# A change to a kernel

A Trainium2 kernel in raw Bass. Each change is traced through the code before it is run; then its result is given, and at the end why.

## The inputs

From the reference program:

~~~python
D_MODEL = 1024
BATCH = 1
SEQ = 256
DEPTH = 2
N_EVEN = (DEPTH + 1) // 2
N_ODD = DEPTH // 2
QBLK = 128
EPS = 1e-6
MASK_VALUE = -1e30
A_WIDTH = D_MODEL // 2
A_HEAD_DIM = 64
A_HEADS = A_WIDTH // (2 * A_HEAD_DIM)
B_WIDTH = D_MODEL - A_WIDTH
POOL_WINDOWS = (2, 4, 8, 16)
B_GROUPS = len(POOL_WINDOWS)
B_GROUP_DIM = B_WIDTH // B_GROUPS
AB_IN = 3 * A_WIDTH + B_WIDTH
C_HEAD_DIM = 64
C_Q_HEADS = D_MODEL // C_HEAD_DIM
C_KV_HEADS = 2
C_GROUP = C_Q_HEADS // C_KV_HEADS
C_WINDOW = 128
C_IN = (C_Q_HEADS + 2 * C_KV_HEADS) * C_HEAD_DIM
D_FF = 2816
CONV_W = 3
DEPTH_2 = 1
CHUNK = 64
D_CONV = 512
CONV_WIDTH = 31
N_HEADS = 8
HEAD_DIM = 64
D_ATTN = N_HEADS * HEAD_DIM
D_MIX = D_CONV + D_ATTN
Q_BLOCK = 128
N_IN = 2 * D_CONV + 3 * D_ATTN + N_HEADS
_drawn_inputs = setup_inputs
def setup_inputs(seed=0):
    out = dict(first_inputs(seed))
    for name, value in second_inputs(seed + 1).items():
        if name != "x":
            out[name + "_2"] = value
    return out
def setup_inputs(seed=0):
    import zlib
    import numpy as np
    out = dict(_drawn_inputs(seed))
    spreads = {}
    factors = {'a_q_norm': 4.709,
     'a_k_norm': 6.053,
     'a_sub_norm': 4.323,
     'c_norm': 7.127,
     'c_q_norm': 8.0,
     'c_k_norm': 8.0,
     'f_norm': 3.123,
     'f_conv_b': 3.071,
     'ffn1_norm_2': 3.961,
     'conv_b_2': 3.643,
     'conv_ln_b_2': 27.436,
     'out_norm_conv_2': 18.201,
     'out_norm_attn_2': 17.165,
     'ffn2_norm_2': 5.096,
     'c_sinks': 8.0,
     'mix_norm_2': 3.588,
     'conv_ln_g_2': 5.511}
    for name, (base, spread) in spreads.items():
        noise = np.random.default_rng([zlib.crc32(name.encode()), seed]).standard_normal(out[name].shape)
        drawn = base * np.exp(spread * noise) if base else spread * noise
        out[name] = __import__('jax').numpy.asarray(drawn.astype(out[name].dtype))
    for name, factor in factors.items():
        out[name] = (out[name] * factor).astype(out[name].dtype)
    return out
~~~

## The kernel

This version passes the check below. Parts that the changes do not touch are left out, as marked.

~~~python
from contextlib import ExitStack
import numpy as np
from concourse import mybir
ALU = mybir.AluOpType
ACT = mybir.ActivationFunctionType
F32 = mybir.dt.float32
F32R = mybir.dt.float32r
P = 128
S = 256
DT = 8
FT = 22
NR = 3
# ... lines 13 to 19 left out
for _n, _w in (("c_norm", 8), ("f_norm0", 8), ("f_norm1", 8), ("ffn1_norm", 8), ("mix_norm", 8),
               ("ffn2_norm", 8), ("a_q", 1), ("a_k", 1), ("a_sub", 1), ("b_scale", 4), ("c_q", 1), ("c_k", 1),
# ... lines 22 to 27 left out
CST = {"ones": (0, 128), "ident": (128, 128), "blk": (256, 128), "mask": (384, 256), "sel": (640, 18)}
NCST = 658
def chunk_plan():
    plan = []
    def project(w, *firsts):
        for a, b in firsts:
            plan.append(("in", w, a, b))
# ... lines 35 to 37 left out
    def ffn(up, down):
        for p in range(FT // 2):
            project(up, (256 * p, 256 * p + 128), (2816 + 256 * p, 2816 + 256 * p + 128))
        rows(down, *range(FT // 2))
    project("ab_w_in", *[(128 * i, 512 + 128 * i) for i in (1, 0, 2, 3)])
# ... lines 43 to 51 stand in the diff
    project("w_in", (128, 640), (256, 768), (0, 512), (384, 896))
    plan.append(("heads", "w_in", 2560))
    project("w_in", (1024, 1536), (1152, 1664), (1280, 1792), (2048, 2176), (1408, 1920), (2304, 2432))
    rows("w_out", 2, 3, 0, 1)
    ffn("ffn2_w13", "ffn2_w2")
# ... lines 57 to 59 left out
class Steps:
    def __init__(self, sem):
        self.sem, self.n = sem, 0
    def up(self):
        self.n += 1
        return self.sem, 1
# ... lines 66 to 71 left out
L0, F0, L1, F1, F2, MIX, F3 = range(7)
# ... lines 73 to 75 left out
FIRST = {L0: 0, F0: 12, L1: 45, F1: 54, F2: 87, MIX: 120, F3: 135}
UNIT = {L0: 0, L1: 4, MIX: 12}
# ... lines 78 to 83 left out
BASE = {L0: 0, F0: 0, L1: 4, F1: 4, F2: 0, MIX: 4, F3: 4}
GAIN = {F0: "f_norm0", L1: "c_norm", F1: "f_norm1", F2: "ffn1_norm", MIX: "mix_norm", F3: "ffn2_norm"}
SCALE = {L0: 1.0, F0: 1.0, L1: 1.0, F1: 1.0, F2: 0.5, MIX: 1.0}
SUMS = {L0: 2, F0: 6, L1: 9, F1: 13, F2: 17, MIX: 20, F3: 24}
L0_M = place(4, 6, 0, 5, 1, 7, 2, 3)
L0_MM = place(0, 2, 1, 3)
G_AT = {L0: 0, F0: 8, L1: 0, F1: 16, F2: 28, MIX: 0, F3: 0}
A_AT = {F0: 16, F1: 24, F2: 4, F3: 0}
# ... lines 92 to 98 stand in the diff
MIX_GLU = place(1, 2, 0, 3)
LEAD = 4
EARLY = 20
MIX_M = place(4, 5, 6, 7, 0, 1, 2, 3)
POOL_TAPS = place(*[(0, j) for j in range(31)], *[(3, j) for j in range(EARLY, 31)])
# ... lines 104 to 106 left out
def low_done(i):
    return 4 if i == 0 else i + 5
def program(nc, x, wst, par_d, cst_d, bias_a_d, bias_c_d, invcnt_d, wgroup_d, fin_d, out):
    ctx = ExitStack()
    with ctx:
        def sb(name, shape, dt=F32, where=ctx):
            return where.enter_context(nc.sbuf_tensor(name, shape, dt))
        def sem(name):
            return ctx.enter_context(nc.semaphore(name))
        psum = ctx.enter_context(nc.psum_tensor("psum", [P, 8, 512], F32))
        bank = [psum[:, i, :] for i in range(8)]
# ... lines 118 to 122 left out
        gain_x = sb("gain_x", [P, DT + DT * S])
        X = gain_x[:, DT:].rearrange("p (a b) -> p a b", a=DT)
        G2room = sb("G2room", [P, DT * 2 * S + 32], F32R)
        def normed(ph):
            a = G2room[:, G_AT[ph]:G_AT[ph] + DT * 2 * S]
            return a.rearrange("p (t a s) -> p t a s", t=DT, a=2)
        cst = sb("cst", [P, NCST])
        par = sb("par", [P, NPAR])
        with ExitStack() as reg:
            bias = sb("bias", [P, 16 * S], F32, reg)
        sb("below_LR", [P, 8 * S])
        LR = sb("LR", [P, DT, S], F32R)
        R = sb("R", [P, S])
        Rt = sb("Rt", [P, S])
        rcol = sb("rcol", [P, 2])
        sq = sb("sq", [P, 2, 512])
        acc = sb("acc", [P, 512])
        eps = sb("eps", [P, 1])
# ... lines 141 to 155 left out
        with ExitStack() as reg:
# ... lines 157 to 159 left out
            QK = sb("QK", [P, 9, S], F32, reg)
            QR = sb("QR", [P, 2, 512], F32, reg)
            Vt = sb("Vt", [P, 2, 512], F32, reg)
# ... lines 163 to 165 left out
            Y = sb("Y", [P, 4, S], F32, reg)
            Ob = sb("Ob", [P, 4, S], F32, reg)
# ... lines 168 to 182 left out
        def col(name, i=0):
            return par[:, PAR[name][0] + i:PAR[name][0] + i + 1]
        def f(ap):
            return ap.bitcast(F32)
        def two(ap):
            return ap.rearrange("p (a b) -> p a b", a=2)
        def Rb():
            return R[:, :].unsqueeze(1).broadcast_to([P, 2, S])
        ident, ones, blk, mask = C("ident"), C("ones"), C("blk"), C("mask")
# ... lines 192 to 194 left out
        cs = [slice(h * 512, h * 512 + 512) for h in range(2)]
        s_par, s_cst, s_ones = sem("s_par"), sem("s_cst"), sem("s_ones")
        s_xin = [sem(f"s_xin{j}") for j in range(4)]
        s_w0 = [sem(f"s_w0_{j}") for j in range(4)]
        s_w1 = [sem(f"s_w1_{j}") for j in range(2)]
        s_ba, s_wg, s_ic, s_bc, s_fin = sem("s_ba"), sem("s_wg"), sem("s_ic"), sem("s_bc"), sem("s_fin")
        s_raw = [sem(f"s_raw{i}") for i in range(NR)]
        s_out = sem("s_out")
        s_hi, s_lo, s_used = sem("s_hi"), sem("s_lo"), sem("s_used")
        s_acc, s_x, s_ghi, s_glo = sem("s_acc"), sem("s_x"), sem("s_ghi"), sem("s_glo")
        s_sq, s_sum, s_nrm, s_rt, s_R, s_Rlog = (sem(n) for n in ("s_sq", "s_sum", "s_nrm", "s_rt", "s_R", "s_Rlog"))
        s_col, s_rcol = sem("s_col"), sem("s_rcol")
        s_ev, s_t2, s_tap, s_silu = sem("s_ev"), sem("s_t2"), sem("s_tap"), sem("s_silu")
        s_side, s_cr = sem("s_side"), sem("s_cr")
        s_yn, s_nhi, s_nlo = sem("s_yn"), sem("s_nhi"), sem("s_nlo")
        s_mul, s_ahi, s_alo, s_pad = sem("s_mul"), sem("s_ahi"), sem("s_alo"), sem("s_pad")
        s_qn, s_qsq, s_blk, s_qln, s_qrs, s_qk = (sem(n) for n in ("s_qn", "s_qsq", "s_blk", "s_qln", "s_qrs", "s_qk"))
        s_sc, s_bias, s_mx, s_exp, s_prob, s_rec, s_prob2 = (
            sem(n) for n in ("s_sc", "s_bias", "s_mx", "s_exp", "s_prob", "s_rec", "s_prob_mix"))
        s_ta, s_tb, s_pt0, s_pta, s_ptb, s_ptb2, s_pv, s_vt = (
            sem(n) for n in ("s_ta", "s_tb", "s_pt_l0", "s_pta", "s_ptb", "s_ptb_mix", "s_pv", "s_vt"))
        s_m0, s_m1, s_m2, s_mhi = sem("s_m_l0"), sem("s_m_l1"), sem("s_m_mix"), sem("s_mhi")
# ... lines 217 to 224 stand in the diff
            sem(n) for n in ("s_fz", "s_fm", "s_f1", "s_fd", "s_tz", "s_cum1", "s_lr0", "s_cum", "s_lr"))
        s_o2, s_n, s_nln, s_nr = sem("s_o2"), sem("s_n"), sem("s_nln"), sem("s_nr")
        s_xs, s_xc, s_xq, s_xln, s_xr, s_xm, s_xsi, s_xq2 = (
            sem(n) for n in ("s_xs", "s_xc", "s_xq", "s_xln", "s_xr", "s_xm", "s_xsi", "s_xq2"))
        s_on2, s_mh2 = sem("s_on2"), sem("s_mh2")
        s_xt, s_xtc, s_last, s_lsq, s_lf, s_lr2, s_sqa = (
            sem(n) for n in ("s_xt", "s_xtc", "s_last", "s_lsq", "s_lf", "s_lr2", "s_sqa"))
        s_vec, s_sca, s_poo = sem("s_vec"), sem("s_sca"), sem("s_poo")
# ... lines 233 to 240 left out
        def _(sp):
            for j in range(4):
                ws = slice(512 * j + (DT if j else 0), 512 * j + DT + 512)
                sp.dma_start(gain_x[:, ws], x[:, ws]).then_inc(s_xin[j], 16)
            sp.dma_start(cst[:, 0:128], cst_d[:, 0:128]).then_inc(s_ones, 16)
            for j in range(2):
                ws = slice(1024 * j, 1024 * j + 1024)
# ... lines 248 to 250 left out
            for i in range(3, NCH):
                if i == FIRST[F0] + 9:
                    sp.wait_ge(s_nlo, 2)
                    sp.dma_start(bias[:, :], bias_c_d).then_inc(s_bc, 16)
# ... lines 255 to 257 left out
                sp.wait_ge(s_lo, low_done(i - NR))
# ... lines 259 to 262 left out
                if i == 4:
                    sp.dma_start(bias[:, 0:4 * S], bias_a_d).then_inc(s_ba, 16)
                if i == 5:
                    sp.dma_start(wgroup, two(wgroup_d)).then_inc(s_wg, 16)
# ... lines 267 to 272 left out
        def _(pe):
            def mm(o, a, b, start, stop):
                return pe.matmul(o, a, b, start=start, stop=stop, skip_group_check=True)
            def three(o, lh, ll, rh, rl, first, last):
                mm(o, lh, rh, first, False)
                mm(o, lh, rl, False, False)
                return mm(o, ll, rh, False, last)
            def weights(i, k):
                return (v.rearrange("p (k n) -> p k n", k=k) for v in halves(i))
            def half(b, i, h, ph=None, G=None):
                h3, l3 = weights(i, DT)
                if G is None:
                    G = normed(phase_of(i))
                if h == 0 and i > 1:
                    pe.wait_ge(s_lo, low_done(i))
                for n in range(2):
                    for k in range(4 * h, 4 * h + 4):
                        if n == 0 and ph is not None:
                            pe.wait_ge(s_glo, 8 * ph + k + 1)
                        if n == 0 and i == 1 and k % 4 == 0:
                            pe.wait_ge(s_lo, 5 + k // 4)
                        ws = slice(n * P, n * P + P)
                        last = three(bank[b][:, n * S:n * S + S], h3[:, k, ws], l3[:, k, ws], G[:, k, 0, :], G[:, k, 1, :],
                                     k == 0 and n == 0, k == DT - 1)
                if h == 1:
                    last.then_inc(s_used, 1)
            def first_chunk(b):
                h3, l3 = weights(0, DT)
                G = normed(L0)
                for j in range(4):
                    for n in range(2):
                        ws = slice(n * P, n * P + P)
                        for k in (2 * j, 2 * j + 1):
                            if n == 0:
                                pe.wait_ge(s_glo, k + 1)
                                pe.wait_ge(s_lo, j + 1)
                            last = three(bank[b][:, n * S:n * S + S], h3[:, k, ws], l3[:, k, ws], G[:, k, 0, :], G[:, k, 1, :],
                                         k == 0 and n == 0, k == DT - 1)
                last.then_inc(s_used, 1)
            def wide(b, i, h, ph=None, conv=None):
                h3, l3 = weights(i, DT)
                G = normed(phase_of(i))
                if h == 0:
                    pe.wait_ge(s_lo, low_done(i))
                for n in range(2):
                    for k in range(4 * h, 4 * h + 4):
# ... lines 319 to 322 left out
                        ws = slice(n * P, n * P + P)
                        mm(bank[b + n], h3[:, k, ws], G[:, k, :, :].rearrange("p a s -> p (a s)"), k == 0, False)
                        last = mm(bank[b + n][:, 0:S], l3[:, k, ws], G[:, k, 0, :], False, k == DT - 1)
                if h == 1:
                    last.then_inc(s_used, 1)
            def tokens_first(b, i):
                h3, l3 = weights(i, DT)
                G = normed(phase_of(i))
                pe.wait_ge(s_lo, low_done(i))
                for t in range(2):
                    for k in range(DT):
                        xs = slice(t * P, t * P + P)
                        last = three(bank[b][:, t * S:t * S + S], G[:, k, 0, xs], G[:, k, 1, xs], h3[:, k, :], l3[:, k, :],
                                     k == 0, k == DT - 1)
                last.then_inc(s_used, 1)
            def norm_sum(ph, by_log):
                if ph == L0:
                    pe.wait_ge(s_sqa, 1)
                    pe.wait_ge(s_ones, 16)
                else:
                    pe.wait_ge(s_sum, SUMS[ph])
                    pe.wait_ge(s_x, 4 * ph)
                if by_log:
                    mm(bank[at(ph, 3)][:, 0:S], ones, acc[:, 0:S], True, False)
                    mm(bank[at(ph, 3)][:, 0:S], ones, acc[:, S:512], False, True).then_inc(s_nrm, 1)
# ... lines 348 to 356 stand in the diff
                pe.wait_ge(s_lo, low_done(i))
                halves = 1 if tokens_out else 2
                def one(kk, b, h):
                    k = 2 * j + kk
                    if tokens_out:
                        xs, ws = slice(b // 2 * P, b // 2 * P + P), slice(b % 2 * 512, b % 2 * 512 + 512)
                        return three(bank[at(ph, b)][:, :], hi[:, k, xs], lo[:, k, xs], h3[:, kk, ws], l3[:, kk, ws],
                                     first and kk == 0, last and kk == 1)
                    ws = slice((2 * b + h) * P, (2 * b + h) * P + P)
                    return three(bank[at(ph, b)][:, h * S:h * S + S], h3[:, kk, ws], l3[:, kk, ws], hi[:, k, :], lo[:, k, :],
# ... lines 367 to 383 left out
                done.then_inc(s_used, 1)
            def down_wide(ph, i, j, ready, free):
                A = A2room[:, A_AT[ph]:A_AT[ph] + FT * 2 * S].rearrange("p (t c) -> p t c", t=FT)
                h3, l3 = weights(i, 2)
                pe.wait_ge(s_lo, low_done(i))
# ... lines 389 to 400 left out
                if j < FP - 1:
                    done.then_inc(s_used, 1)
# ... lines 403 to 509 left out
            def l0():
# ... lines 511 to 538 left out
                def mix_groups(g, b):
                    pe.wait_ge(s_pool, g + 1)
                    wg = wgroup[:, g // 2, (g % 2) * P:(g % 2) * P + P]
                    mm(bank[b][:, 0:S], wg, UP[:, g, 16:272], True, True).then_inc(s_mm, 1)
                def tiles_ready(k):
                    pe.wait_ge(s_m0, L0_M[k])
                def out_free(b):
# ... lines 546 to 549 left out
                    else:
                        pe.wait_ge(s_rcol, 1)
# ... lines 552 to 589 left out
                pe.wait_ge(s_vt, 1)
# ... lines 591 to 593 left out
                pe.wait_ge(s_vt, 2)
# ... lines 595 to 610 left out
            def l1():
                u0 = UNIT[L1]
                def score(i, banks):
                    pe.wait_ge(s_qk, 4 + i // 2 + 1)
                    if i == 0:
                        pe.wait_ge(s_k, 1)
                    elif i == 4:
# ... lines 618 to 620 left out
                    scores(u0 + i, QK[:, i, :], QK[:, 8, :], banks)
                def turn(i):
                    def frees7():
                        if i == 0:
                            pe.wait_ge(s_qn, 6)
                        else:
                            pe.wait_ge(s_pta, i)
                    def frees6():
                        if 0 < i < 3:
                            pe.wait_ge(s_ptb, i)
                        elif i:
                            pe.wait_ge(s_m1, i)
                    pe.wait_ge(s_prob, u0 + i + 1)
                    turn_two(i % NB, frees7, frees6)
                def value(i):
                    pe.wait_ge(s_pta, i + 1)
                    pe.wait_ge(s_ptb, i + 1)
                    if i == 0:
                        pe.wait_ge(s_kln, 1)
                        pe.wait_ge(s_vt, 3)
                    elif i == 1:
# ... lines 642 to 645 left out
                def out_free(b):
                    if b < 2:
                        pe.wait_ge(s_bias, 4 * (u0 + 4))
                    elif b == 2:
                        pe.wait_ge(s_qln, 8)
                    else:
# ... lines 652 to 681 stand in the diff
                blocks(5, 6)
                score(1, (4, 5))
                half(0, c0 + 3, 1)
                pe.wait_ge(s_qn, 5)
                half(1, c0 + 4, 0)
# ... lines 687 to 690 left out
                half(1, c0 + 4, 1)
# ... lines 692 to 717 left out
            def mix():
                u0 = UNIT[MIX]
                c0 = FIRST[MIX]
                def score(i):
# ... lines 722 to 725 left out
                    scores(u0 + i, QK[:, 2 * i, :], QK[:, 2 * i + 1, :], (4, 5), (LR[:, 2 * i, :], LR[:, 2 * i + 1, :]))
# ... lines 727 to 736 left out
                            pe.wait_ge(s_ptb2, i)
                    pe.wait_ge(s_prob2, i + 1)
                    turn_two(i % NB, frees7, frees6)
                def value(i):
                    pe.wait_ge(s_pta, 8 + i + 1)
# ... lines 742 to 748 stand in the diff
                def tiles_ready(k):
                    pe.wait_ge(s_m2, MIX_M[k])
                def out_free(b):
                    if b < 2:
                        pe.wait_ge(s_bias, 4 * (u0 + 4))
                    elif b == 2:
# ... lines 755 to 759 left out
                def forget():
                    h3, l3 = weights(c0 + 4, DT)
                    G = normed(MIX)
                    pe.wait_ge(s_lo, low_done(c0 + 4))
                    for k in range(DT):
                        last = three(bank[2][:, 0:S], h3[:, k, :], l3[:, k, :], G[:, k, 0, :], G[:, k, 1, :], k == 0, k == DT - 1)
                    last.then_inc(s_used, 1)
                def sum_tile(b, tile, n, done):
                    last = mm(bank[b][:, 0:S], ones, tile, n == 0, n == 3)
                    if n == 3:
                        last.then_inc(done, 1)
                def conv_sum(n, i):
# ... lines 772 to 777 left out
                    if n == 0:
                        pe.wait_ge(s_vt, 5)
                    sum_tile(1, Y[:, i, :], n, s_xs)
                def var_sum(n):
                    pe.wait_ge(s_xq, n + 1)
                    if n == 0:
                        pe.wait_ge(s_vt, 5)
# ... lines 785 to 793 left out
                pe.wait_ge(s_x, 4 * F2 + 1)
                half(1, c0, 0, MIX)
                half(3, c0 + 1, 0)
                half(1, c0, 1, MIX)
                norm_sum(MIX, True)
# ... lines 799 to 805 stand in the diff
                half(1, c0 + 3, 0)
                half(1, c0 + 3, 1)
                forget()
                half(3, c0 + 5, 1)
                pe.wait_ge(s_ga, MIX_E[0])
                half(0, c0 + 6, 0)
                half(0, c0 + 6, 1)
                pe.wait_ge(s_ga, MIX_E[3])
                half(1, c0 + 7, 0)
                score(0)
                half(1, c0 + 7, 1)
# ... lines 817 to 822 left out
                half(1, c0 + 9, 0)
                half(1, c0 + 9, 1)
                pe.wait_ge(s_vt, 4)
# ... lines 826 to 861 left out
            def ffn1_free(b):
                if b in (4, 5):
                    pe.wait_ge(s_bias, 4 * (UNIT[L1] + 8))
# ... lines 865 to 885 left out
        def _(act):
# ... lines 887 to 889 left out
            def copy(o, i):
                return act.activation(o, i, ACT.Copy)
# ... lines 892 to 918 left out
            def ffn(ph):
# ... lines 920 to 929 left out
                def side(p, e):
                    act.wait_ge(s_used, USED[c0 + 2 * p + e])
# ... lines 932 to 939 left out
                    copy(o, psum[:, b:b + 2, S:512]).then_inc(s_side, 1)
                def normal_high(h):
                    act.wait_ge(s_yn, 2 * n + h + 1)
                    ks = slice(4 * h, 4 * h + 4)
                    copy(normed(ph)[:, ks, 0, :], Yn[:, ks, :]).then_inc(s_nhi, 1)
                def a_high(p):
                    act.wait_ge(s_mul, FP * n + p + 1)
                    copy(activations(ph)[0][:, 2 * p:2 * p + 2, :], Ab[:, p % 2, :, :]).then_inc(s_ahi, 1)
                for p in range(FP):
# ... lines 949 to 956 left out
                    if p == 0 and conv is not None:
                        table()
                        act.wait_ge(s_nrm, ph + 1)
                        act.activation(Rt[:, :], bank[at(ph, 3)][:, 0:S], ACT.Ln, bias=eps[:, 0:1], scale=1.0 / 1024).then_inc(s_rt, 1)
                        act.wait_ge(s_rt, ph + 1)
                        act.activation(R[:, :], Rt[:, :], ACT.Exp, scale=-0.5).then_inc(s_R, 1)
                    elif p == 0:
                        act.wait_ge(s_nrm, ph + 1)
                        act.activation(Rt[:, :], bank[at(ph, 3)][:, 0:S], ACT.Sqrt, bias=eps[:, 0:1], scale=1.0 / 1024).then_inc(s_rt, 1)
                    if conv is not None:
# ... lines 967 to 972 left out
                        for e in range(4):
# ... lines 974 to 978 left out
                            act.activation(Cb[:, p % 2, e, :], Hb[:, p % 2, e, 2:S + 2], ACT.Identity,
                                           scale=col(f"conv{conv}", 2 * 44 + ch), bias=col(f"convb{conv}", ch)).then_inc(s_t2, 1)
# ... lines 981 to 988 left out
                for j in range(AHEAD[ph]):
                    if c0 + 25 + j < NCH:
                        high(c0 + 25 + j)
                    if ph == F3 and j == 0:
                        for t in range(2):
                            for h in range(2):
                                act.wait_ge(s_xt, 2 * t + h + 1)
                                copy(xt_ap[:, t, cs[h]], bank[at(F3, 4 + 2 * t + h)]).then_inc(s_xtc, 1)
            def q_square(u):
# ... lines 998 to 1000 left out
                act.activation(sq[:, u % 2, :], QR[:, u % 2, :], ACT.Square).then_inc(s_qsq, 1)
            def q_factor(u, b):
                act.wait_ge(s_blk, u + 1)
                act.activation(sq[:, u % 2, :], bank[b][:, :], ACT.Ln, bias=eps[:, 0:1], scale=1.0 / 64).then_inc(s_qln, 1)
                act.wait_ge(s_qln, u + 1)
                act.activation(sq[:, u % 2, :], sq[:, u % 2, :], ACT.Exp, scale=-0.5).then_inc(s_qrs, 1)
            def exps(n, e):
                act.wait_ge(s_mx, n + 1)
                for m in range(2):
                    for qb, (c0, c1, nk) in enumerate(SPANS):
                        k_ = 2 * m + qb
                        last = act.activation(Pb[:, e, m, c0:c1], Pb[:, e, m, c0:c1], ACT.Exp,
# ... lines 1013 to 1019 stand in the diff
                last.then_inc(s_vt, 1)
            def first():
                for j in range(4):
                    ws = slice(512 * j, 512 * j + 512)
                    act.dma_start(raw[:, 0, ws], wst[0][:, ws]).then_inc(s_w0[j], 16)
                table()
                for j in range(4):
                    ws = slice(512 * j, 512 * j + 512)
                    act.wait_ge(s_xin[j], 16)
                    act.activation(normed(L0)[:, 2 * j, 0, :], X[:, 2 * j, :], ACT.Copy, scale=gain_x[:, 2 * j:2 * j + 1]).then_inc(s_ghi, 1)
                    act.wait_ge(s_w0[j], 16)
                    copy(whi[:, 0, ws], raw[:, 0, ws]).then_inc(s_hi, 1)
                    act.activation(normed(L0)[:, 2 * j + 1, 0, :], X[:, 2 * j + 1, :], ACT.Copy, scale=gain_x[:, 2 * j + 1:2 * j + 2]).then_inc(s_ghi, 1)
                def square(j, o):
                    act.activation(two(o), X[:, 2 * j:2 * j + 2, :], ACT.Square).then_inc(s_sq, 1)
                square(0, sq[:, 0, :])
                for j in range(2):
                    ws = slice(1024 * j, 1024 * j + 1024)
                    act.wait_ge(s_w1[j], 16)
                    copy(whi[:, 1, ws], raw[:, 1, ws]).then_inc(s_hi, 1)
# ... lines 1040 to 1044 left out
            def l0():
                def turned(i):
# ... lines 1047 to 1049 left out
                    copy(PT[:, i % 2, 0, :], bank[2][:, 0:384]).then_inc(s_pt0, 1)
                def take(i):
                    act.wait_ge(s_pv, i + 1)
                    copy(Ob[:, i, :], bank[6][:, 0:S])
                    act.activation(Y[:, i, :], bank[6][:, 0:S], ACT.Square).then_inc(s_o, 1)
                def out(i):
                    act.wait_ge(s_z, i + 1)
                    act.activation(Y[:, i, :], bank[7][:, 0:S], ACT.Ln, bias=eps[:, 0:1], scale=1.0 / 128).then_inc(s_zln, 1)
                    act.wait_ge(s_zln, i + 1)
                    act.activation(Y[:, i, :], Y[:, i, :], ACT.Exp, scale=-0.5).then_inc(s_zr, 1)
                    act.wait_ge(s_on, i + 1)
                    copy(Mhi[:, i, :], Ob[:, i, :]).then_inc(s_mhi, 1)
                def group(g, b):
                    act.wait_ge(s_mm, L0_MM[g])
                    act.activation(Mhi[:, 4 + g, :], bank[b][:, 0:S], ACT.Copy, scale=col("b_scale", g)).then_inc(s_mmhi, 1)
# ... lines 1065 to 1069 left out
                act.activation(lamt[:, 2:4], lamt[:, 0:2], ACT.Exp).then_inc(s_lexp, 1)
# ... lines 1071 to 1088 left out
                act.wait_ge(s_used, USED[L0_CHUNK["v0"]])
# ... lines 1090 to 1092 left out
                act.wait_ge(s_used, USED[L0_CHUNK["v1"]])
# ... lines 1094 to 1099 left out
                take(2)
# ... lines 1101 to 1103 left out
                take(3)
# ... lines 1105 to 1111 left out
            def l1():
                u0 = UNIT[L1]
                def exps_sink(i):
                    exps(u0 + i, i % NB)
                    act.wait_ge(s_sd, i + 1)
                    act.activation(st[:, i % NB, 16:20], st[:, i % NB, 12:16], ACT.Exp).then_inc(s_sink, 1)
                def turned(i):
                    act.wait_ge(s_ta, i + 1)
                    if i >= 2:
                        act.wait_ge(s_pv, u0 + i - 1)
                    copy(PT[:, i % 2, :, :].rearrange("p m k -> p (m k)")[:, 0:512], bank[3][:, :]).then_inc(s_pta, 1)
# ... lines 1123 to 1146 stand in the diff
                exps_sink(0)
                exps_sink(1)
                q_square(6)
                q_factor(6, 6)
                exps_sink(2)
# ... lines 1152 to 1179 left out
            def mix():
# ... lines 1181 to 1188 left out
                def products(i, a, b):
                    for j in range(a, b):
# ... lines 1191 to 1196 left out
                        act.activation(PR[:, q % 4, :], UP[:, i, j:j + S], ACT.Copy, scale=col("conv_w", 4 * j + i)).then_inc(s_prod, 1)
# ... lines 1198 to 1206 left out
                def turned(i):
# ... lines 1208 to 1211 left out
                    copy(tflat[:, 0:512], bank[3][:, :]).then_inc(s_pta, 1)
                    act.wait_ge(s_tb, u0 + i + 1)
                    copy(tflat[:, 512:768], bank[2][:, S:512]).then_inc(s_ptb2, 1)
                def out(i):
# ... lines 1216 to 1220 left out
                    act.activation(T[:, i, 0:S], bank[7][:, 0:S], ACT.Square).then_inc(s_o2, 1)
                def forget_log():
                    act.wait_ge(s_fz, 1)
                    act.activation(w1, z, ACT.Abs, bias=col("forget_b")).then_inc(*own.up())
                    act.wait_ge(s_sca, own.n)
                    act.activation(w1, w1, ACT.Exp, scale=-1.0).then_inc(*own.up())
                    act.wait_ge(s_sca, own.n)
                    act.activation(w1, w1, ACT.Ln, bias=ones[:, 0:1]).then_inc(s_f1, 1)
                def forget_copy():
                    act.wait_ge(s_cum1, 1)
                    copy(LR[:, 0, :], w1).then_inc(s_lr0, 1)
# ... lines 1232 to 1366 left out
        def _(dve):
            own = Steps(s_vec)
            def TT(o, a, b, op):
                return dve.tensor_tensor(o, a, b, op)
            def TS1(o, a, s1, op):
                return dve.tensor_scalar(o, a, s1, None, op)
            def STT(o, a, s, b, op0, op1):
                return dve.scalar_tensor_tensor(o, a, s, b, op0, op1)
# ... lines 1375 to 1378 left out
            def residual(ph):
                nxt = ph + 1
                def add(j):
                    xs, b = X[:, 2 * j:2 * j + 2, :], at(ph, 2 * j)
# ... lines 1383 to 1389 left out
                def lows(j):
                    for n in (2 * j, 2 * j + 1):
                        dve.wait_ge(s_ghi, 8 * nxt + n + 1)
                        g = unscaled(nxt)
                        STT(g[:, n, 1, :], X[:, n, :], col(GAIN[nxt], n), f(g[:, n, 0, :]), ALU.mult, ALU.subtract).then_inc(s_glo, 1)
# ... lines 1395 to 1399 left out
            def ffn(ph):
# ... lines 1401 to 1407 left out
                def normal_low(h):
                    dve.wait_ge(s_nhi, 2 * n + h + 1)
                    ks = slice(4 * h, 4 * h + 4)
                    TT(normed(ph)[:, ks, 1, :], Yn[:, ks, :], f(normed(ph)[:, ks, 0, :]), ALU.subtract).then_inc(s_nlo, 1)
# ... lines 1412 to 1422 left out
                for p in range(FP):
# ... lines 1424 to 1432 left out
                    elif p == 0:
                        dve.wait_ge(s_rt, ph + 1)
                        dve.reciprocal(R[:, :], Rt[:, :]).then_inc(s_R, 1)
                    for e in range(2):
# ... lines 1437 to 1440 left out
                        elif conv is not None:
                            dve.wait_ge(s_used, USED[c0 + 2 * p + e])
                            TT(Hb[:, b, 2 * e:2 * e + 2, 2:S + 2], two(bank[at(ph, 2 * p + e)][:, :]), Rb(), ALU.mult).then_inc(s_ev, 1)
# ... lines 1444 to 1447 left out
                    if conv is None:
# ... lines 1449 to 1451 left out
                        TT(Cb[:, b, :, :], Cb[:, b, :, :], R[:, :].unsqueeze(1).broadcast_to([P, 4, S]), ALU.mult).then_inc(s_cr, 1)
# ... lines 1453 to 1462 left out
            def q_take(u, b, i, n):
                e = u % 2
                dve.wait_ge(s_used, USED[i])
                if u % 4 == 0:
                    dve.wait_ge(s_Rlog, n)
                if u % 4 >= 2:
                    dve.wait_ge(s_qk, u - 1)
                TT(two(QR[:, e, :]), two(bank[b][:, :]), Rb(), ALU.mult).then_inc(s_qn, 1)
            def q_scale(u, *dst):
                e = u % 2
                dve.wait_ge(s_qrs, u + 1)
                for h, (g, d) in enumerate(dst):
                    last = STT(d, QR[:, e, h * S:h * S + S], g, sq[:, e, h * S:h * S + S], ALU.mult, ALU.mult)
# ... lines 1476 to 1482 stand in the diff
                    for qb, (c0, c1, nk) in enumerate(SPANS):
                        dve.tensor_tensor_reduce(Pb[:, e, m, c0:c1], bank[banks[m]][:, c0:c1], bias_of(m)[:, S - nk:S], 1.0, init_of(m),
                                                 ALU.add, ALU.max, st[:, e, 2 * m + qb:2 * m + qb + 1]).then_inc(s_bias, 1)
                dve.wait_ge(s_bias, 4 * n + 4)
                TS1(st[:, e, 4:8], st[:, e, 0:4], -1.0, ALU.mult).then_inc(s_mx, 1)
            def first():
                dve.memset(eps[:, :], EPS).then_inc(s_eps, 1)
                for j in range(4):
                    ws = slice(512 * j, 512 * j + 512)
                    def low_half(n):
                        dve.wait_ge(s_ghi, n + 1)
                        STT(normed(L0)[:, n, 1, :], X[:, n, :], gain_x[:, n:n + 1], f(normed(L0)[:, n, 0, :]), ALU.mult, ALU.subtract).then_inc(s_glo, 1)
# ... lines 1495 to 1497 left out
                    TT(wlo[:, 0, ws], raw[:, 0, ws], f(whi[:, 0, ws]), ALU.subtract).then_inc(s_lo, 1)
                    low_half(2 * j + 1)
                for j in range(2):
                    ws = slice(1024 * j, 1024 * j + 1024)
                    dve.wait_ge(s_hi, 5 + j)
                    TT(wlo[:, 1, ws], raw[:, 1, ws], f(whi[:, 1, ws]), ALU.subtract).then_inc(s_lo, 1)
# ... lines 1504 to 1506 left out
            def l0():
                banks = (4, 5, 6, 4)
                def take(i):
                    q_take(i, banks[i], L0_CHUNK[f"q{i}"], 1)
                def scale(i):
                    if i == 0:
                        dve.wait_ge(s_gsc, 1)
                    q_scale(i, (gsc[:, 0:1], QK[:, 2 * i, :]), (col("a_k"), QK[:, 2 * i + 1, :]))
# ... lines 1515 to 1536 left out
                def gains():
# ... lines 1538 to 1540 left out
                    TS1(gsc[:, 2:3], col("a_sub"), 0.8, ALU.mult).then_inc(s_gsc, 1)
# ... lines 1542 to 1551 left out
                def take_u(c):
                    dve.wait_ge(s_used, USED[L0_CHUNK[f"u{c}"]])
                    if c == 0:
                        dve.wait_ge(s_upz, 1)
                    TT(UP[:, 2 * c:2 * c + 2, 16:272], two(bank[(5, 4)[c]][:, :]), Rb(), ALU.mult).then_inc(s_u, 1)
                def group(g, b):
                    dve.wait_ge(s_mmhi, L0_MM[g])
                    STT(Mlo[:, 4 + g, :], bank[b][:, 0:S], col("b_scale", g), f(Mhi[:, 4 + g, :]), ALU.mult, ALU.subtract).then_inc(s_m0, 1)
                def out(i):
                    dve.wait_ge(s_zr, i + 1)
                    STT(Ob[:, i, :], Ob[:, i, :], gsc[:, 2:3], Y[:, i, :], ALU.mult, ALU.mult).then_inc(s_on, 1)
                    dve.wait_ge(s_mhi, i + 1)
                    TT(Mlo[:, i, :], Ob[:, i, :], f(Mhi[:, i, :]), ALU.subtract).then_inc(s_m0, 1)
# ... lines 1565 to 1601 left out
                low(12)
                out(2)
                out(3)
                low(13)
            def l1():
# ... lines 1607 to 1612 stand in the diff
                    q_scale(4 + c, (gsc[:, 1:2], QK[:, 2 * c, :]), (gsc[:, 1:2], QK[:, 2 * c + 1, :]))
                def bias_in(i):
                    e = i % NB
                    if i == 0:
                        dve.wait_ge(s_bc, 16)
                    elif i >= 3:
                        dve.wait_ge(s_tb, 4 + i - 2)
                    biased(u0 + i, e, (4, 5) if i < 4 else (0, 1), lambda m: bias[:, (2 * i + m) * S:(2 * i + m) * S + S],
                           lambda m: par[:, sk + 4 * i + 2 * m:sk + 4 * i + 2 * m + 1])
                    dve.wait_ge(s_mx, u0 + i + 1)
                    TT(st[:, e, 12:16], par[:, sk + 4 * i:sk + 4 * i + 4], st[:, e, 4:8], ALU.add).then_inc(s_sd, 1)
                def normalise(i):
                    e = i % NB
                    dve.wait_ge(s_exp, u0 + i + 1)
                    dve.wait_ge(s_sink, i + 1)
# ... lines 1628 to 1637 left out
                    dve.wait_ge(s_tb, 4 + i + 1)
                    if i >= 2:
                        dve.wait_ge(s_pv, u0 + i - 1)
                    dve.tensor_copy(PT[:, i % 2, :, :].rearrange("p m k -> p (m k)")[:, 512:768], bank[2][:, S:512]).then_inc(s_ptb, 1)
                def out(i):
# ... lines 1643 to 1657 stand in the diff
                low(c0 + 5)
                scale(1)
                take(2)
                normalise(0)
                bias_in(2)
                normalise(1)
                turned(0)
                take(3)
# ... lines 1666 to 1698 left out
            def mix():
                u0 = UNIT[MIX]
                c0 = FIRST[MIX]
                def gates(i):
                    e = i % 2
                    dve.wait_ge(s_used, USED[MIX_CHUNK[f"a{i}"]])
                    if i == 1:
                        dve.wait_ge(s_Rlog, 3)
                    elif i != 2:
                        dve.wait_ge(s_glu, MIX_GLU[2 if i == 0 else 1])
                    TT(two(QR[:, e, :]), two(bank[(0, 1, 3, 1)[i]][:, :]), Rb(), ALU.mult).then_inc(s_ga, 1)
# ... lines 1710 to 1715 left out
                def tap(i, j):
                    y_in = bank[6][:, (i - 1) * S:i * S]
                    y = Y[:, i, :] if j == 30 else y_in
                    if j == 0:
                        dve.wait_ge(s_glu, MIX_GLU[i])
                        dve.tensor_scalar(y, UP[:, i, 0:S], col("conv_w", i), col("conv_b", i), ALU.mult, ALU.add).then_inc(s_tapd, 1)
                    else:
                        dve.wait_ge(s_tapd, DVE_TAPS[i, j - 1])
                        STT(y, UP[:, i, j:j + S], col("conv_w", 4 * j + i), y_in, ALU.mult, ALU.add).then_inc(s_tapd, 1)
                def early(j):
                    if j == 0:
                        dve.wait_ge(s_glu, MIX_GLU[3])
                        dve.tensor_scalar(Y[:, 3, :], UP[:, 3, 0:S], col("conv_w", 3), col("conv_b", 3), ALU.mult, ALU.add).then_inc(s_tape, 1)
                    else:
                        dve.wait_ge(s_tape, j)
                        STT(Y[:, 3, :], UP[:, 3, j:j + S], col("conv_w", 4 * j + 3), Y[:, 3, :], ALU.mult, ALU.add).then_inc(s_tape, 1)
                def forget_sum():
                    dve.wait_ge(s_used, USED[MIX_CHUNK["fl"]])
                    TT(z, bank[2][:, 0:S], R[:, :], ALU.mult).then_inc(s_fz, 1)
                    dve.wait_ge(s_fz, 1)
                    dve.tensor_scalar(w2, z, col("forget_b"), 0.0, ALU.add, ALU.min).then_inc(s_fm, 1)
# ... lines 1737 to 1743 left out
                def forget_parts():
# ... lines 1745 to 1748 left out
                    STT(w1, f(LR[:, 0, :]), cst[:, sel0 + 17:sel0 + 18], w2, ALU.mult, ALU.add).then_inc(s_cum, 1)
                def att_scale(i):
                    dve.wait_ge(s_nr, 1)
                    STT(OR[:, i, :], OR[:, i, :], col("ona", i), acc[:, 0:S], ALU.mult, ALU.mult).then_inc(s_on2, 1)
# ... lines 1753 to 1755 left out
                def center(i):
                    dve.wait_ge(s_xs, 1)
                    STT(Y[:, i, :], bank[1][:, 0:S], -1.0 / 512, Y[:, i, :], ALU.mult, ALU.add).then_inc(s_xc, 1)
                def spread(i):
                    dve.wait_ge(s_xr, 1)
                    TT(Y[:, i, :], Y[:, i, :], Rt[:, :], ALU.mult).then_inc(s_xm, 1)
                def square(i):
                    dve.wait_ge(s_xsi, i + 1)
                    TT(UP[:, i, 0:S], Y[:, i, :], Y[:, i, :], ALU.mult).then_inc(s_xq2, 1)
                def conv_scale(i):
                    dve.wait_ge(s_xr, 2)
                    STT(Y[:, i, :], Y[:, i, :], col("onc", i), Rt[:, :], ALU.mult, ALU.mult).then_inc(s_on2, 1)
                def conv_low(i):
                    dve.wait_ge(s_mh2, 4 + i + 1)
                    TT(Mlo[:, i, :], Y[:, i, :], f(Mhi[:, i, :]), ALU.subtract).then_inc(s_m2, 1)
                def take_q(i):
                    b = (3, 0, 1, 1)[i]
                    dve.wait_ge(s_used, USED[MIX_CHUNK[f"q{i}"]])
                    STT(QK[:, 2 * i, :], bank[b][:, 0:S], 0.125, R[:, :], ALU.mult, ALU.mult)
                    TT(QK[:, 2 * i + 1, :], bank[b][:, S:512], R[:, :], ALU.mult).then_inc(s_qk, 1)
# ... lines 1776 to 1799 left out
                tap(1, 4)
                tap(2, 1)
                tap(1, 5)
                tap(2, 2)
                tap(1, 6)
# ... lines 1805 to 1811 stand in the diff
                tap(1, 9)
                tap(2, 6)
                tap(1, 10)
                glu(3)
                forget_sum()
# ... lines 1817 to 1931 left out
            def last():
                def add(n, t, h):
                    xs = xt_ap[:, t, cs[h]]
# ... lines 1935 to 1941 left out
                def scale(t, h):
                    xs = xt_ap[:, t, cs[h]]
                    dve.wait_ge(s_lr2, t + 1)
                    if t == 0 and h == 0:
                        dve.wait_ge(s_fin, 16)
                    STT(xs, xs, acc[:, 12 + t:13 + t], fin[:, cs[h]], ALU.mult, ALU.mult).then_inc(s_last, 1)
# ... lines 1948 to 1976 left out
            def TT(o, a, b, op):
                return pool.tensor_tensor(o, a, b, op)
# ... lines 1979 to 2155 left out
    put("c_k", np.tile(v["c_k_norm"][0], 2)[:, None])
# ... lines 2157 to 2187 left out
~~~

## The check

Each version is built for the chip and then run in the instruction-level simulator with its race detector on. The run must end, and the outputs must be finite and agree with the reference within bounds. A version can fail by a data race, a semaphore race, a deadlock, NaN or inf, wrong values, a read of memory that it has not written, or a refusal by the build. The simulator fills memory that was never written with NaN and refuses most reads of bytes that still belong to an earlier tile.

## Change 1, to the kernel above

~~~diff
--- before.py
+++ after.py
@@ -43,9 +43,8 @@
     project("ab_w_in", (1536, 1664), (1792, 1920), (1024, 1152), (1280, 1408))
     rows("ab_w_out", 2, 0, 3, 1)
     ffn("f_w_up0", "f_w_down0")
-    project("c_w_in_q", (0, 128), (256, 384))
     project("c_w_in", (1024, 1152))
-    project("c_w_in_q", (512, 640), (768, 896))
+    project("c_w_in_q", (0, 128), (256, 384), (512, 640), (768, 896))
     rows("c_w_out", 0, 1, 2, 3)
     ffn("f_w_up1", "f_w_down1")
     ffn("ffn1_w13", "ffn1_w2")
@@ -92,7 +91,7 @@
 LAST = {FIRST[ph + 1] - 1: ph for ph in (L0, F0, L1, F1, F2, MIX)}
 USED = place(*[i for i in range(NCH - 1) if i not in LAST])
 L0_CHUNK = {"q1": 0, "q0": 1, "q2": 2, "q3": 3, "u0": 4, "u1": 5, "v0": 6, "v1": 7}
-L1_CHUNK = {"q0": 45, "q1": 46, "kv": 47, "q2": 48, "q3": 49}
+L1_CHUNK = {"kv": 45, "q0": 46, "q1": 47, "q2": 48, "q3": 49}
 MIX_CHUNK = {"a1": 120, "a2": 121, "a0": 122, "a3": 123, "fl": 124, "q0": 125, "q1": 126, "q2": 127, "v0": 128,
              "q3": 129, "v1": 130}
 MIX_E = place(1, 2, 0, 3)
@@ -217,8 +216,8 @@
         s_lsum, s_lexp, s_lam, s_gsc, s_eps = sem("s_lsum"), sem("s_lexp"), sem("s_lam"), sem("s_gsc"), sem("s_eps")
         s_o, s_z, s_zln, s_zr, s_on, s_u, s_pool, s_mm, s_mmhi, s_upz = (
             sem(n) for n in ("s_o", "s_z", "s_zln", "s_zr", "s_on", "s_u", "s_pool", "s_mm", "s_mmhi", "s_upz"))
-        s_k, s_kv, s_ksq, s_kb, s_kln, s_kn, s_sd, s_sink, s_o1 = (
-            sem(n) for n in ("s_k", "s_kv", "s_ksq", "s_kb", "s_kln", "s_kn", "s_sd", "s_sink", "s_o1"))
+        s_k, s_kv, s_vx, s_ksq, s_kb, s_kln, s_kn, s_sd, s_sink, s_o1 = (
+            sem(n) for n in ("s_k", "s_kv", "s_vx", "s_ksq", "s_kb", "s_kln", "s_kn", "s_sd", "s_sink", "s_o1"))
         s_ga, s_sg, s_glu, s_tapp, s_tapd, s_tape, s_prod, s_up30 = (
             sem(n) for n in ("s_ga", "s_sg", "s_glu", "s_tapp", "s_tapd", "s_tape", "s_prod", "s_up30"))
         s_fz, s_fm, s_f1, s_fd, s_tz, s_cum1, s_lr0, s_cum, s_lr = (
@@ -348,9 +347,9 @@
                 else:
                     mm(bank[at(ph, 3)][:, 0:S], ones, acc[:, 0:S], True, True).then_inc(s_nrm, 1)
             def norm_columns(n):
-                pe.wait_ge(s_Rlog, n + 1)
+                pe.wait_ge(s_Rlog, (1, 3)[n])
                 for i in range(2):
-                    last = mm(bank[(3, 7, 7)[n]][:, S + i:S + i + 1], R[0:1, i * P:i * P + P], ones[0:1, 0:1], True, True)
+                    last = mm(bank[(3, 7)[n]][:, S + i:S + i + 1], R[0:1, i * P:i * P + P], ones[0:1, 0:1], True, True)
                 last.then_inc(s_col, 1)
             def add_rows(ph, i, j, hi, lo, first, last, tiles_ready, frees, kt2, tokens_out=False):
                 h3, l3 = weights(i, 2)
@@ -652,30 +651,28 @@
                         pe.wait_ge(s_m1, 2)
                 def rows(j):
                     add_rows(L1, FIRST[L1] + 5 + j, j, Mhi, Mlo, j == 0, j == 3, tiles_ready, out_free, 4)
+                def k_block():
+                    pe.wait_ge(s_ksq, 1)
+                    mm(bank[7][:, 0:S], blk, Y[:, 0, :], True, True).then_inc(s_kb, 1)
+                def v_turn():
+                    pe.wait_ge(s_kv, 1)
+                    for t in range(2):
+                        last = pe.transpose(bank[7][:, S + t * P:S + t * P + P], Ob[:, 1, t * P:t * P + P], ident)
+                    last.then_inc(s_vx, 1)
                 c0 = FIRST[L1]
                 pe.wait_ge(s_x, 4 * F0 + 1)
-                half(1, c0, 0, L1)
+                half(0, c0, 0, L1)
+                half(1, c0 + 1, 0)
+                half(0, c0, 1, L1)
+                half(1, c0 + 1, 1)
+                norm_sum(L1, True)
                 pe.wait_ge(s_x, 4 * F0 + 2)
-                half(3, c0 + 1, 0)
-                half(1, c0, 1, L1)
-                norm_sum(L1, True)
-                h3, l3 = weights(c0 + 2, DT)
-                G = normed(L1)
-                pe.wait_ge(s_lo, low_done(c0 + 2))
-                for k in range(DT):
-                    three(bank[0][:, 0:S], h3[:, k, 0:P], l3[:, k, 0:P], G[:, k, 0, :], G[:, k, 1, :], k == 0, k == DT - 1)
-                for t in range(2):
-                    for k in range(DT):
-                        xs = slice(t * P, t * P + P)
-                        last = three(bank[0][:, S + t * P:S + t * P + P], G[:, k, 0, xs], G[:, k, 1, xs],
-                                     h3[:, k, P:S], l3[:, k, P:S], k == 0, k == DT - 1)
-                last.then_inc(s_used, 1)
-                norm_columns(1)
+                half(3, c0 + 2, 0)
                 blocks(4, 6)
-                half(3, c0 + 1, 1)
-                pe.wait_ge(s_ksq, 1)
-                pe.wait_ge(s_rcol, 2)
-                mm(bank[7][:, 0:S], blk, Y[:, 0, :], True, True).then_inc(s_kb, 1)
+                k_block()
+                half(3, c0 + 2, 1)
+                v_turn()
+                pe.wait_ge(s_kv, 1)
                 half(0, c0 + 3, 0)
                 score(0, (4, 5))
                 pe.wait_ge(s_qln, 5)
@@ -742,7 +739,7 @@
                     pe.wait_ge(s_ptb2, i + 1)
                     pe.wait_ge(s_vt, 3 + i // 2 + 1)
                     if i == 0:
-                        pe.wait_ge(s_rcol, 3)
+                        pe.wait_ge(s_rcol, 2)
                     else:
                         pe.wait_ge(s_o2, i)
                     values(i % 2, 7, lambda m: 128 * i + 64 * m)
@@ -799,7 +796,7 @@
                 half(3, c0 + 1, 1)
                 half(0, c0 + 2, 0)
                 half(0, c0 + 2, 1)
-                norm_columns(2)
+                norm_columns(1)
                 pe.wait_ge(s_ga, MIX_E[2])
                 half(3, c0 + 5, 0)
                 pe.wait_ge(s_ga, MIX_E[1])
@@ -1013,7 +1010,7 @@
                                               bias=st[:, e, 4 + k_:5 + k_], accum_out=st[:, e, 8 + k_:9 + k_])
                 last.then_inc(s_exp, 1)
             def take_v(n, c, b):
-                act.wait_ge(s_rcol, (1, 1, 2, 3, 3)[n])
+                act.wait_ge(s_rcol, (1, 1, 2, 2, 2)[n])
                 for t in range(2):
                     last = act.activation(Vt[:, t, c * S:c * S + S], bank[b][:, t * S:t * S + S], ACT.Copy,
                                           scale=rcol[:, t:t + 1])
@@ -1123,24 +1120,27 @@
                 def out(i):
                     act.wait_ge(s_pv, u0 + i + 1)
                     copy(Mhi[:, i, :], bank[7 if i < 2 else 2][:, 0:S]).then_inc(s_o1, 1)
+                def k_square():
+                    act.wait_ge(s_kv, 1)
+                    act.activation(Y[:, 0, :], Ob[:, 0, :], ACT.Square).then_inc(s_ksq, 1)
+                def k_factor():
+                    act.wait_ge(s_kb, 1)
+                    act.activation(Y[:, 0, :], bank[7][:, 0:S], ACT.Ln, bias=eps[:, 0:1], scale=1.0 / 64).then_inc(s_kln, 1)
+                    act.wait_ge(s_kln, 1)
+                    act.activation(Y[:, 0, :], Y[:, 0, :], ACT.Exp, scale=-0.5).then_inc(s_kn, 1)
+                def v_take():
+                    act.wait_ge(s_vx, 1)
+                    copy(Vt[:, :, 0:P], two(bank[7][:, S:512])).then_inc(s_vt, 1)
                 c0 = FIRST[L1]
                 high(c0 + 2)
                 high(c0 + 3)
                 norm_log(L1, 1)
+                k_square()
                 q_square(4)
                 high(c0 + 4)
-                act.wait_ge(s_used, USED[L1_CHUNK["kv"]])
-                act.wait_ge(s_rcol, 2)
-                act.wait_ge(s_kv, 1)
-                for j in range(2):
-                    last = act.activation(Vt[:, j, 0:P], bank[0][:, S + j * P:S + j * P + P], ACT.Copy, scale=rcol[:, j:j + 1])
-                last.then_inc(s_vt, 1)
-                act.activation(Y[:, 0, :], Ob[:, 0, :], ACT.Square).then_inc(s_ksq, 1)
                 q_factor(4, 6)
-                act.wait_ge(s_kb, 1)
-                act.activation(Y[:, 0, :], bank[7][:, 0:S], ACT.Ln, bias=eps[:, 0:1], scale=1.0 / 64).then_inc(s_kln, 1)
-                act.wait_ge(s_kln, 1)
-                act.activation(Y[:, 0, :], Y[:, 0, :], ACT.Exp, scale=-0.5).then_inc(s_kn, 1)
+                k_factor()
+                v_take()
                 q_square(5)
                 q_factor(5, 6)
                 high(c0 + 5)
@@ -1476,7 +1476,7 @@
                 last.then_inc(s_qk, 1)
             def columns(n):
                 dve.wait_ge(s_col, n + 1)
-                dve.tensor_copy(rcol[:, :], bank[(3, 7, 7)[n]][:, S:S + 2]).then_inc(s_rcol, 1)
+                dve.tensor_copy(rcol[:, :], bank[(3, 7)[n]][:, S:S + 2]).then_inc(s_rcol, 1)
             def biased(n, e, banks, bias_of, init_of):
                 for m in range(2):
                     dve.wait_ge(s_sc, 2 * n + m + 1)
@@ -1607,6 +1607,13 @@
                 u0 = UNIT[L1]
                 c0 = FIRST[L1]
                 banks = (1, 3, 0, 1)
+                def kv_take():
+                    dve.wait_ge(s_used, USED[L1_CHUNK["kv"]])
+                    dve.wait_ge(s_Rlog, 2)
+                    TT(Ob[:, 0:2, :], two(bank[0][:, :]), Rb(), ALU.mult).then_inc(s_kv, 1)
+                def k_scale():
+                    dve.wait_ge(s_kn, 1)
+                    STT(QK[:, 8, :], Ob[:, 0, :], col("c_k"), Y[:, 0, :], ALU.mult, ALU.mult).then_inc(s_k, 1)
                 def take(c):
                     q_take(4 + c, banks[c], L1_CHUNK[f"q{c}"], 2)
                 def scale(c):
@@ -1643,15 +1650,12 @@
                     dve.wait_ge(s_o1, i + 1)
                     TT(Mlo[:, i, :], bank[7 if i < 2 else 2][:, 0:S], f(Mhi[:, i, :]), ALU.subtract).then_inc(s_m1, 1)
                 low(c0 + 2)
+                kv_take()
+                take(0)
                 low(c0 + 3)
-                take(0)
+                scale(0)
+                k_scale()
                 low(c0 + 4)
-                columns(1)
-                dve.wait_ge(s_used, USED[L1_CHUNK["kv"]])
-                TT(Ob[:, 0, :], bank[0][:, 0:S], R[:, :], ALU.mult).then_inc(s_kv, 1)
-                scale(0)
-                dve.wait_ge(s_kn, 1)
-                STT(QK[:, 8, :], Ob[:, 0, :], col("c_k"), Y[:, 0, :], ALU.mult, ALU.mult).then_inc(s_k, 1)
                 take(1)
                 bias_in(0)
                 bias_in(1)
@@ -1805,7 +1809,7 @@
                 tap(2, 3)
                 tap(1, 7)
                 tap(2, 4)
-                columns(2)
+                columns(1)
                 tap(1, 8)
                 tap(2, 5)
                 gates(3)
~~~

### Trace

1. Inventory, in diff order.
- `chunk_plan`: the kv chunk moves ahead of the four q chunks.
- `L1_CHUNK`: kv 45, q0 46, q1 47, q2 48, q3 49.
- Semaphore `s_vx` is new.
- `norm_columns`: the `s_Rlog` wait becomes `(1, 3)[n]`, the banks `(3, 7)`.
- PE `l1`: new `k_block` (bank 7, columns 0:256) and `v_turn` (bank 7, columns 256:512). The kv product becomes `half(0, c0, ...)`, q0 goes to bank 1 and q1 to bank 3. The token-major V product, `norm_columns(1)` and the `s_rcol` 2 wait go.
- PE `mix`: `s_rcol` 3 becomes 2, `norm_columns(2)` becomes `(1)`.
- ACT: the `take_v` table changes; `k_square`, `k_factor` and `v_take` are new.
- DVE: `columns` banks, new `kv_take` and `k_scale`, a reordered L1 start, and `columns(1)` in mix.

2. Chunk numbering. FIRST[L1] is 45, and five chunks fill 45 to 49 in both versions. PE now finishes c0 (kv), c0+1 (q0), c0+2 (q1) in ascending order, each `half(..., 1)` giving one `s_used`. `USED` is built in ascending order, so each wait names its own chunk. Columns 1024:1152 and 1152:1280 give K in bank 0 columns 0:256 and V, feature-major, in 256:512, which is what `two(bank[0])` splits.

3. Renumbered norm columns. Only two uses remain. In MIX, PE waits `s_Rlog` 3 and raises `s_col` to 2; `columns(1)` waits 2, reads bank 7 and raises `s_rcol` to 2. `value(0)` waits 2, and `take_v` for n = 3, 4 waits 2. The counts agree in the printed lines. The new `rcol` write is separated from the L0 reads by the whole chain of `s_vt` waits and residuals.

4. Are banks 0, 1 and 3 free at the new first writes? F0 has base 0. `half(0, c0, 0, L1)` follows `s_x` ≥ 5. Its k = 3 trip waits `s_glo` ≥ 8*2+4 = 20, so X tile 3, and with it the second add of F0, is complete. That covers banks 0 to 3 if one add takes two banks. The body of `add` is left out, but bank 1 already followed `s_x` 5 before, and `half(3, c0 + 2, 0)` follows both `s_x` 6 and `norm_sum`, which waits `s_x` 8. Bank 0 as an `add(0)` operand goes with `at(F0, 0)`. No fault appears.

5. Deadlock walk.
- PE: kv, q0, `norm_sum`, q1 first half, `blocks(4, 6)`.
- - ACT: high 47, high 48, `norm_log`, then `k_square` waits `s_kv`.
- DVE: low 47, then `kv_take` needs `USED[45]` and `s_Rlog` 2, both given by the two chains above. Next `take(0)`, which releases `q_square(4)` and so `blocks(4, 6)`.
- `k_block` needs `s_ksq`, already given. `low(48)` follows high 48. `scale(0)` needs `q_factor(4)`, and `k_scale` needs `k_factor`, which needs `s_kb`.
- - ACT `high(c0 + 4)` needs `USED[45]`, given before `norm_sum`.
- `v_take` needs `s_vx`, which PE raises after q1's second half; that half has no wait of its own.

Every wait has an earlier producer; no cycle.

6. New reads and data. `Ob[:, 1, :]` is written by `kv_take` (`Ob[:, 0:2, :]`) and read by `v_turn` after `s_kv` ≥ 1. `Ob` may overlie FFN storage, but the write follows `s_Rlog` 2, which descends from `norm_sum` after `s_x` 8. The transposes are fp32, SBUF to PSUM, 128 by 128, two blocks into 256:384 and 384:512. `v_take` reads `[P, 2, 128]` into `Vt[:, :, 0:P]`. R is multiplied in before the turn, so dropping the `rcol` scale is right. `s_vt` still rises once, to 3. Values hold.

7. Bank 0 and bank 1 reuse. `half(0, c0 + 3, 0)` follows `s_kv` ≥ 1, after DVE read all of bank 0. `half(1, c0 + 4, 0)` follows `s_qn` ≥ 5, which is `take(0)`, the reader of bank 1. `take(1)` reads bank 3 after `USED[47]`. These close.

8. Bank 7. `norm_sum` writes 0:256 and ACT's `norm_log` reads it. `k_block` waits `s_ksq` 1, and `k_square` sits behind `norm_log` and behind `s_kv`, which itself needs `s_Rlog` 2. So `k_block`'s write is ordered after that read.

9. Is `v_turn`'s write to bank 7 ordered against the ACT read of bank 7? The reader is `act.activation(Y[:, 0, :], bank[7][:, 0:S], ACT.Ln, ...)` in `k_factor`, started by `s_kb` ≥ 1 and ending in `s_kln`. The writer is `pe.transpose(bank[7][:, S + t * P:...], ...)`. PE between them runs `k_block`, then `half(3, c0 + 2, 1)`: h is 1 and ph is None, so neither `s_lo` nor `s_glo` is waited on. `v_turn` waits only `s_kv` ≥ 1, met before `k_square` began. No PE wait on `s_kln` or on anything ACT does after `s_kb` stands before the transposes. In the other direction, ACT waits `s_vx` only in `v_take`, after `k_factor`. The two accesses are unordered.

10. Do disjoint columns save it? The Trainium skill's page "PSUM — Partial Sum Buffer" says a TensorE write and a ScalarE access to one bank and quadrant at the same time collide even at disjoint columns, and that guarding goes by bank and quadrant, not by address. Here all 128 partitions take part on both sides. The kernel's own waits follow this rule. The removed `pe.wait_ge(s_rcol, 2)` held the `blk` product to 0:256 until DVE had read bank 7 column 256 onward. `frees6` at i = 3 waits `s_m1` 3, so that readers of bank 2 columns 0:256 finish before a turn into its upper half, which DVE copies from 256:512.

11. Does timing separate them? After `s_kb`, PE has 4 × 2 × 3 = 24 matmuls of 256 columns before `v_turn`. ACT, behind the `q_square(4)` that `blocks(4, 6)` waited for, has `high(c0 + 4)`, a copy over 2048 columns, and `q_factor(4, 6)`, a Ln and an Exp over 512 columns, before its 256-column Ln. The Ln may often finish first, but that is only duration; no semaphore makes it so. A detector that goes by ordering reports it on any schedule.

12. Later bank 7 users. `value(0)` waits both `s_kln` 1 and `s_vt` 3, so its write is behind both ACT reads. The only open pair is that of step 9.

13. Weighing. The renumbering, data flow and waits hold, and neither deadlock nor wrong counts show. What remains is the unguarded pair in bank 7: PE transposes into columns 256:512 against ACT's Ln on columns 0:256. The forecast is a PSUM bank conflict reported as a data race. The doubt is whether the detector judges by whole bank and by ordering rather than by observed overlap.

Verdict before the run: it fails with a data race (chance of passing: 24 in 100).

### Result

The version failed with a data race.

~~~text
PsumBankConflict: PSUM bank conflict (core 0): Activation READ(psum) and the earlier PE WRITE(psum) both use PSUM bank 7, partitions 0-31, and nothing orders them: the earlier instruction is PE instruction #1903 and engine Activation is only synchronized with PE instructions through #1877.
Prior Instruction I-2516 :  PE Matmult out=[dt.float32@psum_set+3968:[[4096, 128], [1, 128]]] in=[dt.float32@cst_set+128:[[658, 128], [1, 128]], dt.float32@Ob_set+384:[[1024, 128], [1, 128]]] start_tensor_calc=True stop_tensor_calc=True is_transpose=True tile_size=(128, 128) tile_position=(0, 0)  update:S[s_vx]++1
Current Instruction I-7846 : ACT Activation wait:S[s_kb]>=1 out=[dt.float32@Y_set:[[1024, 128], [1, 256]]] in=[dt.float32@psum_set+3584:[[4096, 128], [1, 256]], dt.float32@eps_set:[[1, 128], [1, 1]], 0.015625, 0] func=ActivationFunctionType.Ln  update:S[s_kln]++1
~~~

## Trying a fix

Step 9 found this. PE's Matmult is the second transpose of `v_turn`, at 3968 = 3584 + 384 in bank 7, raising `s_vx`; Activation's Ln is `k_factor`'s, reading from 3584 and raising `s_kln`. `v_turn` must wait for `s_kln`.

~~~diff
--- before.py
+++ after.py
@@ -657,4 +657,5 @@
                 def v_turn():
                     pe.wait_ge(s_kv, 1)
+                    pe.wait_ge(s_kln, 1)
                     for t in range(2):
                         last = pe.transpose(bank[7][:, S + t * P:S + t * P + P], Ob[:, 1, t * P:t * P + P], ident)
~~~

The Ln is the last read of `k_block`'s output and raises `s_kln` itself, so both transposes now follow it. The Ln needs `s_kb` and the earlier `blocks(4, 6)`, both issued before `v_turn`; ACT waits for `s_vx` only later, so no cycle appears. `v_take` stays ordered before `value(0)` through `s_vt` 3. The remaining risk is a second conflict in left-out lines or in reused storage such as `Ob`. Chance of passing: 86 in 100.

The patched version passed the check.

The run confirms that the wait on `s_kln` orders the transposes behind the Ln and deadlocks nothing; the patched version was not run on a chip. The patch cures the fault and keeps the whole change. It gives up any overlap of the transposes, and of PE work queued behind them, with that Ln. Calling `v_turn()` just before `k_block()` should also do, since `s_kb` would then follow the transposes; no run tested that.

## Why change 1 failed

The deciding rule is in the Trainium skill's "PSUM — Partial Sum Buffer": guard by bank × quadrant, since disjoint columns still collide. Before the change V was built token-major in bank 0, so no PE write to bank 7 stood between the `blk` product and `value(0)`, which waits for `s_kln` 1. By that page a coincident access on a chip raises `PSUM_COLLISION` and can return wrong data, so the failing version could give an error and wrong values on a chip; whether the two accesses would coincide there was not tested.

The trace in hindsight. The forecast was right. Step 9 decided it, and step 10 supplied the bank rule. Step 11's "The Ln may often finish first" was a guess about duration: the message calls the PE write the earlier access, and the step rightly built nothing on it. Step 3's claim about `rcol` reads and step 10's about which half of bank 2 the turn writes lean partly on left-out code, as do step 8's account of `norm_log` and step 4's of `add`. The result settles the doubt in step 13: the detector judges by bank and by ordering, not by columns. The patched version passes with that one order supplied, so the fault hid no second one that the check finds.

To carry over. When a change puts a new PE write into the unused half of a PSUM bank, check that semaphores order it, on one side or the other, against every ScalarE or VectorE read or write anywhere in that bank and quadrant.
